# A change to a kernel

A Trainium2 kernel in raw Bass. Each change is traced through the code before it is run; then its result is given, and at the end why.

## The inputs

From the reference program:

~~~python
D_MODEL = 2048
BATCH = 1
SEQ = 512
DEPTH = 2
CHUNK = 64
HEAD_DIM = 64
D_MIX = D_MODEL
A_HEADS = (D_MIX // 2) // HEAD_DIM
A_WIDTH = A_HEADS * HEAD_DIM
A_LEFT_CHUNKS = 8
A_BAND = (A_LEFT_CHUNKS + 1) * CHUNK
MAX_REL_DIST = 128
B_HEADS = (D_MIX - A_WIDTH) // HEAD_DIM
B_WIDTH = B_HEADS * HEAD_DIM
B_KV_HEADS = max(1, B_HEADS // 8)
B_KV_WIDTH = B_KV_HEADS * HEAD_DIM
B_WINDOW = 128
B_BAND_CHUNKS = max(1, B_WINDOW // CHUNK)
B_BAND = B_BAND_CHUNKS * CHUNK
ROPE_THETA = 10000.0
EPS = 1e-6
NEG = -1e30
COL_SIZES = [A_WIDTH, A_WIDTH, A_WIDTH, A_WIDTH, B_WIDTH, B_KV_WIDTH, B_KV_WIDTH, B_WIDTH]
D_IN = sum(COL_SIZES)
SPLITS = [int(v) for v in np.cumsum(COL_SIZES)[:-1]]
kernel_name = "hybrid_chunked_relbias_swa_sink_gated"
_drawn_inputs = setup_inputs
def setup_inputs(seed: int = 0) -> dict:
    key = jax.random.key(seed)
    ks = jax.random.split(key, 8)
    x = jax.random.normal(ks[0], (BATCH, SEQ, D_MODEL), jnp.float32)
    norm_g = 1.0 + 0.02 * jax.random.normal(ks[1], (DEPTH, D_MODEL), jnp.float32)
    w_in = jax.random.normal(ks[2], (DEPTH, D_MODEL, D_IN), jnp.float32) * (D_MODEL ** -0.5)
    a_rel_bias = 0.1 * jax.random.normal(ks[3], (DEPTH, A_HEADS, 2 * MAX_REL_DIST + 1), jnp.float32)
    b_sinks = 0.5 * jax.random.normal(ks[4], (DEPTH, B_HEADS), jnp.float32)
    w_out = jax.random.normal(ks[5], (DEPTH, D_MIX, D_MODEL), jnp.float32) * (D_MIX ** -0.5)
    final_norm_g = 1.0 + 0.02 * jax.random.normal(ks[6], (D_MODEL,), jnp.float32)
    return {"x": x, "norm_g": norm_g, "w_in": w_in, "a_rel_bias": a_rel_bias,
            "b_sinks": b_sinks, "w_out": w_out, "final_norm_g": final_norm_g}
def setup_inputs(seed=0):
    import zlib
    import numpy as np
    out = dict(_drawn_inputs(seed))
    spreads = {}
    factors = {'norm_g': 8.0, 'a_rel_bias': 8.0, 'b_sinks': 8.0, 'final_norm_g': 2.79}
    for name, (base, spread) in spreads.items():
        noise = np.random.default_rng([zlib.crc32(name.encode()), seed]).standard_normal(out[name].shape)
        drawn = base * np.exp(spread * noise) if base else spread * noise
        out[name] = __import__('jax').numpy.asarray(drawn.astype(out[name].dtype))
    for name, factor in factors.items():
        out[name] = (out[name] * factor).astype(out[name].dtype)
    return out
~~~

## The kernel

This version passes the check below. Parts that the changes do not touch are left out, as marked.

~~~python
from contextlib import ExitStack
import numpy as np
import concourse.bass as bass
from concourse import mybir
F32 = mybir.dt.float32
F32R = mybir.dt.float32r
ALU = mybir.AluOpType
ACT = mybir.ActivationFunctionType
P = 128
SEQ = 512
D_MODEL = 2048
DEPTH = 2
HEAD_DIM = 64
CHUNK = 64
# ... lines 15 to 17 left out
REL = 257
EPS = 1e-6
ROPE_THETA = 10000.0
SCALE = HEAD_DIM ** -0.5
NEG = -1e30
LOWEST = 3.0e38
KT = D_MODEL // P
QT = SEQ // P
PAIRS = A_WIDTH // P
PTS = 4
KC = KT // PTS
A_SLOTS = 4 * PAIRS
IN_TILES = (4 * A_WIDTH + 2 * B_WIDTH + 2 * KV_WIDTH) // P
OUT_TILES = D_MODEL // P
TILES = IN_TILES + OUT_TILES
W_PAD = 2
E_A = 8
E_B = 4
E_LAYER = PAIRS * (E_A + E_B)
V_LAYER = PAIRS + 1
ROPES = PAIRS + 1
ROWS_LAYER = 2 * (PAIRS - 1) * (PTS - 1)
PV_A = (6, 11)
PV_B = (5, 7)
TURN_A = tuple(range(2, 2 + E_A))
TURN_B = (2, 3, 5, 6)
# ... lines 44 to 49 stand in the diff
PT_B = 896
PT_COLS = 2 * PT_B
N_CONST = 5
def trunk(nc, xT, w, rb, sinks, gains, cos, sin, eye, flip, ext, xs, out):
    with ExitStack() as ctx:
# ... lines 55 to 58 left out
        def sem(name):
            return ctx.enter_context(nc.semaphore(name))
        act_hi = sb("act_hi", [P, KT, SEQ], F32R)
        act_lo = sb("act_lo", [P, KT, SEQ], F32R)
        xy = sb("xy", [P, KT, SEQ])
        w_raw = sb("w_raw", [P, 2, KT * P])
        w_hi = sb("w_hi", [P, 2, KT * P], F32R)
        w_lo = sb("w_lo", [P, 2, KT * P], F32R)
# ... lines 67 to 73 left out
        probs = sb("probs", [P, 2, SEQ])
        temp = sb("temp", [P, 7, SEQ])
        rstd = sb("rstd", [P, SEQ])
        r_cols = sb("r_cols", [P, QT])
        cos_sb = sb("cos_sb", [P, SEQ])
        sin_sb = sb("sin_sb", [P, SEQ])
        eye_sb = sb("eye_sb", [P, P])
        flip_sb = sb("flip_sb", [P, P])
        ones_sb = sb("ones_sb", [P, P])
        mask_b = sb("mask_b", [P, 192])
        gain_sb = sb("gain_sb", [P, (DEPTH + 1) * KT])
        nsink = sb("nsink", [P, DEPTH * 2 * PAIRS])
        psink = sb("psink", [P, DEPTH * 2 * PAIRS])
        psink_now = sb("psink_now", [P, 2])
        nsink_now = sb("nsink_now", [P, 2])
        eps_sb = sb("eps_sb", [P, 1])
        scrap = sb("scrap", [P, 2])
# ... lines 91 to 95 left out
        t_q, t_k, t_sw, t_ot, t_gate, t_graw, t_cos = (temp[:, i, :] for i in range(7))
        t_v = t_q
        res = [t_q, t_k]
        sq = [t_sw, t_ot]
        acc = [t_graw, t_gate]
        ext_sb = temp[0:2 * PAIRS * DEPTH, 0:2, :].rearrange("p a b -> p (a b)")[:, 0:EXT]
# ... lines 102 to 104 left out
        ps_s = [bank("ps_s0"), bank("ps_s1")]
        ps_t = [bank("ps_t0"), bank("ps_t1")]
        ps_o = [bank("ps_o0"), bank("ps_o1")]
        const_in = sem("const_in")
        gains_in = sem("gains_in")
        const_set = sem("const_set")
        rb_in = sem("rb_in")
        ext_made = sem("ext_made")
# ... lines 113 to 119 stand in the diff
        h_lo_done = sem("h_lo_done")
        w_hi_done = sem("w_hi_done")
        w_lo_done = sem("w_lo_done")
        proj_done = sem("proj_done")
        rows_done = sem("rows_done")
# ... lines 125 to 131 stand in the diff
        sqrt_done = sem("sqrt_done")
        root_done = sem("root_done")
        spread_done = sem("spread_done")
# ... lines 135 to 140 left out
        k_done = sem("k_done")
# ... lines 142 to 161 left out
        y_hi_done = sem("y_hi_done")
        y_lo_done = [sem("y_lo_done0"), sem("y_lo_done1")]
        res_in = [sem("res_in0"), sem("res_in1")]
# ... lines 165 to 170 stand in the diff
        w_v = w.rearrange("n p c -> (n p) c")
        block = ctx.enter_context(nc.Block())
        def tile0(L):
# ... lines 174 to 182 left out
        def chunk(c):
            return slice(c * KC * P, (c + 1) * KC * P)
# ... lines 185 to 188 left out
        def xy_tile(j):
            if isinstance(j, int):
                return xy[:, j, :]
            return xy[:, bass.ds(j, 1), :].rearrange("p o s -> p (o s)")
        def turned_views(kind, pt, ps, e):
            if kind == "a":
                i = e % QT
                first = pt[:, i * P:(i + 1) * P]
                dst = bass.AP(tensor=first.tensor, offset=first.offset,
                              ap=[list(first.ap[0]), [PT_STEP, i + 1], [1, P]])
                return dst, ps[:, 0:(i + 1) * P].rearrange("p (k c) -> p k c", c=P)
            first = e // 2 * PT_B
# ... lines 201 to 208 stand in the diff
        def _(sp):
            def prefetch(T, s):
                sp.wait_ge(w_lo_done, T * PTS + (s + 1) * PTS)
                sp.dma_start(w_raw[:, s % 2, :], w_v[bass.ds(T * P + (s + 2) * P, P), :]).then_inc(w_in[s % 2], 16)
            def load_strips(L, a):
                pair = ext[bass.ds((L * PAIRS + a) * 2, 2), :]
                top = bass.AP(tensor=pair.tensor, offset=pair.offset, ap=[[1, 64], [EXT, 2], [1, SEQ]])
                end = bass.AP(tensor=pair.tensor, offset=pair.offset + 64, ap=[[1, 64], [EXT, 2], [1, SEQ - CHUNK]])
# ... lines 217 to 249 stand in the diff
                load_strips(L, 0)
                with sp.Fori(1, PAIRS) as u:
                    for s in range(4):
                        prefetch(T + u * 4, s)
                    load_strips(L, u)
                for s in range(4):
                    prefetch(T + A_SLOTS, s)
                with sp.Fori(1, PAIRS) as u:
# ... lines 258 to 264 stand in the diff
                    prefetch(T + IN_TILES, s)
# ... lines 266 to 281 stand in the diff
                wh = w_hi[:, n % 2, k * P:(k + 1) * P]
                wl = w_lo[:, n % 2, k * P:(k + 1) * P]
# ... lines 284 to 295 stand in the diff
                    mm = product(ps[:, :], s, k, k == 0, last)
                    if last:
                        mm.then_inc(proj_done, 1)
                if count:
                    mm.then_inc(rows_done, 1)
            def wait_bank(T, s):
                pe.wait_ge(proj_free, T + (s - 1))
            def turn_v(v):
                pe.wait_ge(proj_free, v)
                for t in range(QT):
                    mm = pe.transpose(ps_o[0][:, t * P:(t + 1) * P], t_v[:, t * P:(t + 1) * P], eye_sb[:, :])
                mm.then_inc(v_turned, 1)
            def scores_a(g, v, e0, e):
                h, i = divmod(e, QT)
                if e == 0:
                    pe.wait_ge(q_done, g + 1)
                    pe.wait_ge(k_done, v + 1)
# ... lines 313 to 315 left out
                dst = ps_s[e % 2][:, 0:n]
                qs = q_st[:, h, i * P:(i + 1) * P]
                pe.matmul(dst, qs, k_hi2[:, h, 0:n], start=True, stop=False)
                pe.matmul(dst, qs, k_lo2[:, h, 0:n], start=False, stop=True).then_inc(s_done, 1)
            def turn_a(e0, e):
# ... lines 321 to 327 left out
                mm.then_inc(turned, 1)
# ... lines 329 to 405 left out
            def mean_square(L):
                for src, ready, count in ((acc[1], acc_done[1], L * (KT // 2 - 1) + (KT // 2 - 1)),
                                          (acc[0], acc_done[0], L * (KT // 2) + KT // 2),
                                          (sq[1], sq_done, L * KT + KT)):
                    pe.wait_ge(ready, count)
                    for t in range(QT):
                        mm = pe.matmul(ps_s[0][:, t:t + 1], src[:, t * P:(t + 1) * P], ones_sb[:, 0:1],
# ... lines 413 to 422 stand in the diff
            pe.sem_inc(rows_done, PTS - 1)
# ... lines 424 to 440 stand in the diff
                unit(T + (A_SLOTS + 4), 2, att_b(L, 0, 0), True)
                with pe.Fori(2, PAIRS // 2 + 1) as u:
                    unit(T + (u * 2 + (A_SLOTS + 2)), 2, att_b(L, u - 1, 0), False)
# ... lines 444 to 453 left out
                for pt in range(PTS):
                    attend(last_att, pt)
                    for k, part in passes[pt * n:(pt + 1) * n]:
                        if part == "hi":
                            if k % KC == 0:
                                pe.wait_ge(w_lo_done, O * PTS + (k // KC + 1))
# ... lines 460 to 462 left out
                        mm = pe.matmul(ps_proj[0][:, :], (w_lo if part == "lo of w" else w_hi)[:, 0, k * P:(k + 1) * P],
                                       (act_lo if part == "lo" else act_hi)[:, k, :],
                                       start=k == 0 and part == "hi", stop=False)
                mm.then_inc(part_done, 1)
# ... lines 467 to 470 left out
                for s in range(2):
                    project(O, s, PTS - 1, ks=[KT - 1], ready=y_ready if s == 0 else None)
                with pe.Fori(1, OUT_TILES // 2) as o:
                    for s in range(2):
                        pe.wait_ge(x_ready, L * KT + (o * 2 + (KT + s - 1)))
                        for pt in range(PTS):
# ... lines 477 to 482 stand in the diff
                return nc.scalar.activation(dst, src, ACT.Copy, scale=scale)
            def split_w(T, s, c, part=None):
                if c == 0:
                    act.wait_ge(w_in[s % 2], T * 8 + ((s - s % 2) * 8 + 16))
                if part is not None and c == 0:
                    act.wait_ge(part_done, part + 1)
                if c == (0 if part is None else PTS - 1):
                    act.wait_ge(proj_done, T + s)
                copy(w_hi[:, s % 2, chunk(c)], w_raw[:, s % 2, chunk(c)]).then_inc(w_hi_done, 1)
            def hi_v_a(v):
                act.wait_ge(v_turned, v + 1)
                copy(v_st[:, 0:1024].rearrange("p (t r c) -> p t r c", t=QT, c=64)[:, :, 0::3, :],
                     ps_o[0][:, :].rearrange("p (t r c) -> p t r c", t=QT, c=64)).then_inc(v_hi_done, 1)
            def hi_v_b(v):
                act.wait_ge(v_turned, v + 1)
                for kv in range(2):
                    src = ps_o[0][:, :].rearrange("p (t r c) -> p t r c", t=QT, c=64)[:, :, kv, :]
                    copy(b_v[:, kv, :, 0:64], src)
                    last = copy(b_v[:, kv, :, 128:192], src)
                last.then_inc(v_hi_done, 1)
            def hi_q(src_ready, g, reverse):
                src_ready()
                for h in range(2):
                    rows = slice(64 * h, 64 * h + 64)
                    dst = q_st[rows, h, :].rearrange("p (t c) -> p t c", t=QT)
                    src = t_q[rows, :].rearrange("p (t c) -> p t c", t=QT)
                    last = copy(dst, src[:, :, ::-1] if reverse else src, scale=SCALE)
                last.then_inc(q_hi_done, 1)
            def hi_k(src_ready):
# ... lines 512 to 515 left out
                last.then_inc(k_hi_done, 1)
# ... lines 517 to 545 left out
            def half_out(g, h):
                act.wait_ge(o_done, g * 2 + (h + 1))
                copy(t_ot[64 * h:64 * h + 64, :], ps_o[h][64 - 64 * h:128 - 64 * h, :]).then_inc(o_half, 1)
# ... lines 549 to 551 left out
            def attend(att, p, other=lambda: None):
                kind, g, v, e0, kv = att
                steps, turn, pv = (E_A, TURN_A, PV_A) if kind == "a" else (E_B, TURN_B, PV_B)
# ... lines 555 to 562 left out
            def square(L, j, half, par):
                act.wait_ge(x_ready, L * KT + (j + 1))
                act.wait_ge(acc_done[par], L * (KT // 2 - par) + half)
                nc.scalar.activation(sq[par], xy_tile(j), ACT.Square).then_inc(sq_done, 1)
            def unit(T, L, slots, att, last, nxt, extra=()):
                for s in range(slots):
                    for pt in range(PTS):
# ... lines 570 to 575 left out
                        if p == 1 and att is not None:
                            gate(T, -4 if att[0] == "a" or last == "vb" else -1, att[1])
                        duties(T, L, p, nxt)
                        if p >= slots * PTS - len(extra):
                            extra[p - slots * PTS]()
# ... lines 581 to 589 stand in the diff
                        hi_q(lambda: act.wait_ge(rope_done, L * ROPES + 1), g, False)
                    if p == 14:
                        hi_k(lambda: act.wait_ge(rope_done, L * ROPES + 2))
                if kind == "b":
                    if p == 6:
                        hi_q(lambda: act.wait_ge(rope_done, v), g, False)
            def load_table(column):
                copy(scrap[:, column:column + 1], eps_sb[:, :])
            def root(L):
                act.wait_ge(ms_done, L + 1)
# ... lines 600 to 617 stand in the diff
                        act.wait_ge(proj_done, T + 1)
# ... lines 619 to 639 stand in the diff
                unit(T + (A_SLOTS + 4), L, 2, att_b(L, 0, 0), "vb", ("b", pair_b(L, 1), L * ROPES + 3))
                with act.Fori(2, PAIRS // 2 + 1) as u:
# ... lines 642 to 648 left out
                def hi_y(k):
                    if k % KC == 0 and k // KC < PTS - 1:
                        act.wait_ge(rows_done, L * ROWS_LAYER + (ROWS_LAYER // 2 + k // KC + 1))
                    if k == KT - KC:
                        act.wait_ge(proj_done, O + 1)
                    if k in (0, KT - 2, KT - 1):
                        act.wait_ge(y_done, pair_b(L, PAIRS - 1) + {0: -1, KT - 2: 0, KT - 1: 1}[k])
                    copy(act_hi[:, k, :], xy[:, k, :]).then_inc(y_hi_done, 1)
# ... lines 657 to 678 left out
                square(L + 1, 0, 0, 0)
                with act.Fori(1, OUT_TILES // 2) as o:
                    for s in range(2):
                        for pt in range(PTS):
# ... lines 683 to 690 stand in the diff
                if scale is None:
                    return nc.vector.tensor_tensor(dst, src, hi, ALU.subtract)
                return nc.vector.scalar_tensor_tensor(out=dst, in0=src, scalar=scale, in1=hi, op0=ALU.mult,
                                                      op1=ALU.subtract)
            def split_w(T, s, c):
# ... lines 696 to 701 stand in the diff
                                               op0=ALU.mult, op1=ALU.mult).then_inc(proj_free, 1)
            def swap(T, s, src):
                dve.wait_ge(proj_free, T + (s + 1))
                for r in range(4):
                    last = nc.vector.tensor_copy(t_sw[32 * r:32 * r + 32, :], src[32 * (r ^ 1):32 * (r ^ 1) + 32, :])
                last.then_inc(swapped, 1)
            def lo_q(g, reverse):
                dve.wait_ge(q_hi_done, g + 1)
                for h in range(2):
                    own, other = slice(64 * h, 64 * h + 64), slice(64 - 64 * h, 128 - 64 * h)
                    dst = q_st[other, h, :].rearrange("p (t c) -> p t c", t=QT)
                    hi = q_st[own, h, :].bitcast(F32).rearrange("p (t c) -> p t c", t=QT)
                    src = t_q[own, :].rearrange("p (t c) -> p t c", t=QT)
                    last = low(dst, src[:, :, ::-1] if reverse else src, hi, SCALE)
                last.then_inc(q_done, 1)
            def lo_k(v):
                dve.wait_ge(k_hi_done, v + 1)
                for h in range(2):
                    own = slice(64 * h, 64 * h + 64)
                    for half in range(2):
                        last = low(k_lo2[64 * half:64 * half + 64, h, :], t_k[own, :], k_hi2[own, h, :].bitcast(F32))
                last.then_inc(k_done, 1)
# ... lines 724 to 781 left out
            def gated(g, tile):
                dve.wait_ge(o_sum, g * 2 + 2)
                dve.wait_ge(gate_done, g + 1)
                nc.vector.tensor_tensor(xy_tile(tile), xy_tile(tile), t_gate, ALU.mult).then_inc(y_done, 1)
            def gate(g):
                dve.wait_ge(tanh_done, g + 1)
                nc.vector.scalar_tensor_tensor(out=t_gate, in0=t_gate, scalar=1.0, in1=t_graw, op0=ALU.add,
                                               op1=ALU.mult).then_inc(gate_done, 1)
            def take_sinks(L, b):
                col = (L * PAIRS + b) * 2
                nc.vector.tensor_copy(nsink_now[:, :], nsink[:, bass.ds(col, 2)]).then_inc(sink_copied, 1)
                nc.vector.tensor_copy(psink_now[:, :], psink[:, bass.ds(col, 2)]).then_inc(sink_copied, 1)
                dve.wait_ge(sink_copied, col + 2)
            def attend(att, p, L, ab, tile, other=lambda: None):
                kind, g, v, e0, kv = att
                steps, turn, pv = (E_A, TURN_A, PV_A) if kind == "a" else (E_B, TURN_B, PV_B)
# ... lines 798 to 810 left out
                if p < steps:
                    invert(kind, e0, p, (L * PAIRS + ab) * E_B)
            def duties(T, L, p, nxt):
                kind, g, v, b = nxt
# ... lines 815 to 828 stand in the diff
                        take(T, 1, t_q)
                        lo_q(g, True)
                    if p == 12:
                        take(T, 2, t_k)
# ... lines 833 to 870 left out
            def residual(L, j, half, par, n):
                dve.wait_ge(proj_done, n + 2)
                dve.wait_ge(res_in[par], (L * (OUT_TILES // 2) + half) * 16 + 16)
                nc.vector.tensor_tensor(xy_tile(j), ps_proj[par][:, :], res[par], ALU.add
                                        ).then_inc(x_ready, 1)
                dve.wait_ge(x_ready, L * KT + (KT + 1 + j))
                dve.sem_inc(proj_free, 1)
            def last_residual(L):
                dve.wait_ge(proj_done, tile0(L) + 1)
                dve.wait_ge(res_in[1], L * (OUT_TILES // 2 * 16))
                nc.vector.tensor_tensor(xy[:, KT - 1, :], ps_proj[1][:, :], res[1], ALU.add).then_inc(x_ready, 1)
                dve.wait_ge(x_ready, L * KT + KT)
                dve.sem_inc(proj_free, 1)
            def sum_odd(L, j, half, src=sq[1]):
                dve.wait_ge(sq_done, L * KT + (j + 1))
                if isinstance(half, int) and half == 0:
                    nc.vector.tensor_copy(acc[1], src).then_inc(acc_done[1], 1)
                else:
                    dve.wait_ge(acc_done[1], L * (KT // 2 - 1) + half)
                    nc.vector.tensor_tensor(acc[1], acc[1], src, ALU.add).then_inc(acc_done[1], 1)
            def invert_root(L):
                dve.wait_ge(sqrt_done, L + 1)
                nc.vector.reciprocal(r_cols[:, :], r_cols[:, :]).then_inc(root_done, 1)
            def take_rstd(L):
                dve.wait_ge(spread_done, L + 1)
                nc.vector.tensor_copy(rstd[:, :], ps_s[1][:, :]).then_inc(rstd_done, 1)
                dve.wait_ge(rstd_done, L + 1)
            nc.vector.memset(ones_sb[:, :], 1.0).then_inc(const_set, 1)
            nc.vector.memset(eps_sb[:, :], EPS).then_inc(const_set, 1)
# ... lines 900 to 903 left out
            nc.vector.memset(strips[64:P, :, SEQ - CHUNK:SEQ], NEG).then_inc(const_set, 1)
            with dve.Fori(0, DEPTH) as L:
                T = tile0(L)
# ... lines 907 to 941 stand in the diff
                     ("b0", pair_b(L, 0), L * V_LAYER + PAIRS, 0))
                dve.wait_ge(pads_zero, L + 1)
                carry_wait(dve)
# ... lines 945 to 953 left out
                def lo_y(k):
                    if k % 2:
                        dve.wait_ge(y_hi_done, L * KT + (k + 1))
                        low(act_lo[:, k, :], xy[:, k, :], act_hi[:, k, :].bitcast(F32)).then_inc(y_lo_done[1], 1)
# ... lines 958 to 977 left out
                for first in (True, False):
# ... lines 979 to 988 left out
                    else:
                        with dve.Fori(2, OUT_TILES // 2) as o:
                            body(o)
# ... lines 992 to 1011 stand in the diff
                pool.wait_ge(swapped, r + 1)
# ... lines 1013 to 1034 stand in the diff
                rope(B + 1, t_q, L * ROPES)
                rope(B + 2, t_k, L * ROPES + 1)
                pool.wait_ge(turned, step_b(L, 0))
                carry_wait(pool)
                for c in (0, 256):
                    last = nc.gpsimd.memset(probs[:, :, c:c + CHUNK], 0.0)
                last.then_inc(pads_zero, 1)
                with pool.Fori(1, PAIRS) as b:
                    rope(B + (b * 2 + 2), t_q, L * ROPES + (b + 1))
                for k in range(0, KT, 2):
                    pool.wait_ge(y_hi_done, L * KT + (k + 1))
                    nc.gpsimd.tensor_tensor(act_lo[:, k, :], xy[:, k, :], act_hi[:, k, :].bitcast(F32),
                                            ALU.subtract).then_inc(y_lo_done[0], 1)
# ... lines 1048 to 1053 stand in the diff
    ang = np.arange(SEQ, dtype=f32)[None, :] * inv[:, None]
    c, s = np.cos(ang).astype(f32), np.sin(ang).astype(f32)
    return np.concatenate([c, c, c, c]), np.concatenate([-s, s, -s, s])
# ... lines 1057 to 1069 left out
def kernel(**inputs):
    import concourse.bacc as bacc
    from concourse.bass_utils import run_bass_kernel_spmd
    x, w_in, w_out = inputs["x"], inputs["w_in"], inputs["w_out"]
    w = np.zeros((DEPTH * TILES + W_PAD, P, KT * P), w_in.dtype)
    for layer in range(DEPTH):
        for n in range(TILES):
            src = (w_in[layer][:, tile_columns()[n]:tile_columns()[n] + P] if n < IN_TILES
# ... lines 1078 to 1080 left out
    cos, sin = tables()
    arrays = {
# ... lines 1083 to 1089 left out
        "eye": np.eye(P, dtype=np.float32),
        "flip": np.ascontiguousarray(np.eye(P, dtype=np.float32)[::-1]),
    }
    nc = bacc.Bacc("TRN2", target_bir_lowering=False, num_devices=1)
# ... lines 1094 to 1100 stand in the diff
    return np.ascontiguousarray(r.results[0]["out"].T)[None]
~~~

## The check

Each version is built for the chip and then run in the instruction-level simulator with its race detector on. The run must end, and the outputs must be finite and agree with the reference within bounds. A version can fail by a data race, a semaphore race, a deadlock, NaN or inf, wrong values, a read of memory that it has not written, or a refusal by the build. The simulator fills memory that was never written with NaN and refuses most reads of bytes that still belong to an earlier tile.

## Change 1, to the kernel above

~~~diff
--- before.py
+++ after.py
@@ -44,6 +44,8 @@
 N_SET = 7
 X_TILES = (2, 2, 4, 4, 4)
 X_FIRST = tuple(sum(X_TILES[:c]) for c in range(len(X_TILES)))
+OUT_POOL = (0, 1, 2, 3, 4)
+OUT_DVE = tuple(k for k in range(KT) if k not in OUT_POOL)
 OUT_KS = (range(0, 3), range(3, 6), range(6, 10), range(10, KT - 1))
 EXT = 640
 PT_STEP = 384
@@ -113,7 +115,7 @@
         ext_out = sem("ext_out")
         x_in = [sem(f"x_in{c}") for c in range(len(X_TILES))]
         w_in = [sem("w_in0"), sem("w_in1")]
-        w_first = [sem(f"w_first{c}") for c in range(PTS - 1)] + [w_in[0]]
+        w_first = [[sem(f"w_first{n}_{c}") for c in range(PTS - 1)] + [w_in[n % 2]] for n in range(3)]
         x_ready = sem("x_ready")
         x_stored = sem("x_stored")
         h_hi_done = sem("h_hi_done")
@@ -125,7 +127,6 @@
         part_done = sem("part_done")
         proj_free = sem("proj_free")
         sq_done = sem("sq_done")
-        sq_even_done = sem("sq_even_done")
         nsink_set = sem("nsink_set")
         acc_done = [sem("acc_done0"), sem("acc_done1")]
         ms_done = sem("ms_done")
@@ -165,6 +166,9 @@
         pads_zero = sem("pads_zero")
         sink_copied = sem("sink_copied")
         out_made = sem("out_made")
+        pool_made = sem("pool_made")
+        gained = sem("gained")
+        final_rstd = sem("final_rstd")
         carried = sem("carried")
         out_stored = sem("out_stored")
         xT_v = xT.rearrange("(k p) s -> p k s", p=P)
@@ -201,8 +205,12 @@
             if e % 2 == 0:
                 return pt[:, first:first + 384], ps[:, 0:384]
             return pt[:, first + 384:first + PT_B], ps[:, :]
-        def sq_odd(j):
-            return sq[1] if j % 4 == 3 else probs[:, 0, :]
+        def sq_first(j):
+            if j % 2:
+                return sq[1] if j % 4 == 3 else probs[:, 0, :]
+            return sq[0] if j % 4 == 2 else probs[:, 1, :]
+        def turn(n, c):
+            return c * 2 + n + 1
         def carry_wait(eng):
             eng.sem_inc(carried, 1)
         @block.sync
@@ -217,33 +225,47 @@
                 sp.dma_start(strips[0:64, :, :], top).then_inc(strips_in, 16)
                 sp.dma_start(strips[64:P, :, 0:SEQ - CHUNK], end).then_inc(strips_in, 16)
             def load_residual(L, j, par):
-                sp.dma_start(res[par], xs[bass.ds(L * (KT * P) + j * P, P), :]).then_inc(res_in[par], 16)
+                with sp.If(L < 1):
+                    rows = xT[j * P:(j + 1) * P, :] if isinstance(j, int) else xT[bass.ds(j * P, P), :]
+                    sp.dma_start(res[par], rows).then_inc(res_in[par], 16)
+                with sp.If(L > 0):
+                    sp.dma_start(res[par], xs[bass.ds(j * P, P), :]).then_inc(res_in[par], 16)
             def store_x(L, j):
                 with sp.If(L < DEPTH - 1):
                     sp.wait_ge(x_ready, L * KT + (j + (KT + 1)))
-                    sp.dma_start(xs[bass.ds(L * (KT * P) + (j + KT) * P, P), :], xy_tile(j)).then_inc(x_stored, 16)
-            sp.dma_start(w_raw[:, 0, chunk(0)], w[0][:, chunk(0)]).then_inc(w_first[0], 16)
+                    sp.dma_start(xs[bass.ds(j * P, P), :], xy_tile(j)).then_inc(x_stored, 16)
+            def load_chunk(n, c):
+                sp.dma_start(w_raw[:, n % 2, chunk(c)], w[n][:, chunk(c)]).then_inc(w_first[n][c], 16)
+            def load_x(c):
+                k, n = X_FIRST[c], X_TILES[c]
+                sp.dma_start(xy[:, k:k + n, :], xT_v[:, k:k + n, :]).then_inc(x_in[c], 16)
+            load_chunk(0, 0)
             sp.dma_start(gain_sb[:, :], gains).then_inc(gains_in, 16)
-            for c, (k, n) in enumerate(zip(X_FIRST, X_TILES)):
-                sp.dma_start(xy[:, k:k + n, :], xT_v[:, k:k + n, :]).then_inc(x_in[c], 16)
-                if c + 1 < PTS:
-                    sp.dma_start(w_raw[:, 0, chunk(c + 1)], w[0][:, chunk(c + 1)]).then_inc(w_first[c + 1], 16)
-            for c, n in enumerate(X_TILES):
-                if c == len(X_TILES) - 1:
-                    sp.dma_start(w_raw[:, 1, :], w[1]).then_inc(w_in[1], 16)
-                sp.wait_ge(x_in[c], 16)
-                sp.sem_inc(x_ready, n)
+            load_x(0)
+            load_x(1)
+            load_chunk(1, 0)
+            for c in range(1, PTS):
+                load_chunk(0, c)
+                load_x(c + 1)
+                load_chunk(1, c)
             sp.dma_start(ext_sb[:, EXT - REL:EXT], rb).then_inc(rb_in, 16)
             sink_rows = bass.AP(tensor=sinks.tensor, offset=sinks.offset, ap=[[0, P], [1, DEPTH * 2 * PAIRS]])
             sp.dma_start(psink[:, :], sink_rows).then_inc(const_in, 16)
-            for dst, src in ((cos_sb, cos), (sin_sb, sin), (eye_sb, eye), (flip_sb, flip)):
+            for dst, src in ((eye_sb, eye), (flip_sb, flip)):
+                sp.dma_start(dst[:, :], src).then_inc(const_in, 16)
+            for c, n in enumerate(X_TILES):
+                sp.wait_ge(x_in[c], 16)
+                sp.sem_inc(x_ready, n)
+            for c in range(PTS):
+                sp.wait_ge(w_lo_done, turn(0, c))
+                load_chunk(2, c)
+            for dst, src in ((cos_sb, cos), (sin_sb, sin)):
                 sp.dma_start(dst[:, :], src).then_inc(const_in, 16)
             with sp.Fori(0, DEPTH) as L:
                 T = tile0(L)
-                for s in range(2):
-                    prefetch(T, s)
-                with sp.If(L < 1):
-                    sp.dma_start(xs[0:D_MODEL, :], xT).then_inc(x_stored, 16)
+                with sp.If(L > 0):
+                    prefetch(T, 0)
+                prefetch(T, 1)
                 for s in range(2, 4):
                     prefetch(T, s)
                 sp.wait_ge(ext_out, 16)
@@ -258,7 +280,9 @@
                     for s in range(2):
                         prefetch(T + (u * 2 + (A_SLOTS + 2)), s)
                 sp.wait_ge(q_done, pair_b(L, PAIRS))
-                sp.wait_ge(x_stored, L * (16 * OUT_TILES) + 16)
+                carry_wait(sp)
+                with sp.If(L > 0):
+                    sp.wait_ge(x_stored, 16 * OUT_TILES)
                 for s in range(2):
                     load_residual(L, s, s)
                 for s in range(2):
@@ -266,16 +290,17 @@
                 with sp.Fori(1, OUT_TILES // 2) as o:
                     for s in range(2):
                         sp.wait_ge(x_ready, L * KT + (o * 2 + (s + KT - 1)))
+                        carry_wait(sp)
                         load_residual(L, o * 2 + s, s)
                         store_x(L, o * 2 + (s - 2))
                         prefetch(T + (o * 2 + IN_TILES), s)
                 for s in range(2):
                     store_x(L, OUT_TILES - 2 + s)
-            for k in range(KT):
-                sp.wait_ge(out_made, k + 1)
+            for n, k in enumerate(OUT_DVE):
+                sp.wait_ge(out_made, n + 1)
                 sp.dma_start(out[k * P:(k + 1) * P, :], xy[:, k, :]).then_inc(out_stored, 16)
             sp.wait_ge(out_stored, 16 * KT)
-            sp.wait_ge(x_stored, 16 + (DEPTH - 1) * 16 * OUT_TILES)
+            sp.wait_ge(x_stored, (DEPTH - 1) * 16 * OUT_TILES)
         @block.tensor
         def _(pe):
             def product(dst, n, k, start, stop):
@@ -284,12 +309,12 @@
                 pe.matmul(dst, wh, act_hi[:, k, :], start=start, stop=False)
                 pe.matmul(dst, wh, act_lo[:, k, :], start=False, stop=False)
                 return pe.matmul(dst, wl, act_hi[:, k, :], start=False, stop=stop)
-            def project(T, s, pt, ks=None, ready=None, ps=None, count=False):
+            def project(T, s, pt, ks=None, ready=None, ps=None, count=False, split=None):
                 ps = ps_proj[s % 2] if ps is None else ps
                 ks = range(pt * KC, (pt + 1) * KC) if ks is None else ks
                 for k in ks:
                     if k % KC == 0 or k == ks[0]:
-                        pe.wait_ge(w_lo_done, T * PTS + (s * PTS + k // KC + 1))
+                        pe.wait_ge(w_lo_done, T * PTS + (s * PTS + k // KC + 1) if split is None else split)
                     if ready is not None:
                         ready(k)
                     last = k == KT - 1
@@ -413,10 +438,10 @@
                                        start=src is acc[1] and t == 0, stop=src is sq[1] and t == QT - 1,
                                        skip_group_check=True)
                 mm.then_inc(ms_done, 1)
-            def spread(L):
+            def spread(L, ps=ps_s[1]):
                 pe.wait_ge(root_done, L + 1)
                 for t in range(QT):
-                    mm = pe.matmul(ps_s[1][:, t * P:(t + 1) * P], r_cols[:, t:t + 1].to_broadcast([P, P]), eye_sb[:, :],
+                    mm = pe.matmul(ps[:, t * P:(t + 1) * P], r_cols[:, t:t + 1].to_broadcast([P, P]), eye_sb[:, :],
                                    start=True, stop=True)
                 mm.then_inc(spread_done, 1)
             pe.sem_inc(proj_done, 1)
@@ -424,17 +449,25 @@
             pe.wait_ge(const_set, N_SET)
             with pe.Fori(0, DEPTH) as L:
                 T = tile0(L)
-                for s in range(4):
-                    if s == 3:
-                        wait_bank(T, s)
+                def h_ready(k):
+                    pe.wait_ge(h_lo_done, L * KT + (k + 1))
+                with pe.If(L < 1):
                     for pt in range(PTS):
-                        if s == 2 and pt == 1:
+                        project(T, 0, pt, ready=h_ready, split=turn(0, pt))
+                        project(T, 1, pt, ps=ps_o[1], split=turn(1, pt))
+                with pe.If(L > 0):
+                    for pt in range(PTS):
+                        project(T, 0, pt, ready=h_ready)
+                    for pt in range(PTS):
+                        project(T, 1, pt, ps=ps_o[1])
+                for s in (2, 3):
+                    for pt in range(PTS):
+                        project(T, s, pt, ps=ps_o[0] if s == 2 else None)
+                        if s == 2 and pt == PTS - 1:
+                            mean_square(L)
+                            pe.wait_ge(const_in, 16 * N_CONST)
+                        if s == 3 and pt == 0:
                             spread(L)
-                        project(T, s, pt, ready=(lambda k: pe.wait_ge(h_lo_done, L * KT + (k + 1))) if s == 0 else None,
-                                ps=ps_o[0] if s == 2 else None)
-                    if s == 1:
-                        mean_square(L)
-                        pe.wait_ge(const_in, 16 * N_CONST)
                 with pe.Fori(1, PAIRS) as u:
                     unit(T + u * 4, 4, att_a(L, u - 1), True)
                 unit(T + A_SLOTS, 4, att_a(L, PAIRS - 1), True)
@@ -477,6 +510,7 @@
                             project(O + o * 2, s, pt, count=s == 1 and pt < PTS - 1)
             mean_square(DEPTH)
             spread(DEPTH)
+            spread(DEPTH, ps_t[0])
         @block.scalar
         def _(act):
             def copy(dst, src, scale=1.0):
@@ -581,9 +615,9 @@
             def duties(T, L, p, nxt):
                 kind, g, v = nxt
                 if kind in ("a", "a_first"):
-                    if p == (8 if kind == "a" else 10):
+                    if p == (8 if kind == "a" else 13):
                         hi_q(lambda: act.wait_ge(proj_free, T + 2), g, True)
-                    if p == 13:
+                    if p == (13 if kind == "a" else 14):
                         hi_k(lambda: act.wait_ge(proj_free, T + 3))
                 if kind == "b0":
                     if p == 10:
@@ -600,18 +634,28 @@
                 nc.scalar.activation(r_cols[:, :], ps_s[0][:, 0:QT], ACT.Sqrt, scale=1.0 / D_MODEL,
                                      bias=eps_sb[:, 0:1]).then_inc(sqrt_done, 1)
             act.wait_ge(const_set, N_SET)
+            def split_first(n, c):
+                act.wait_ge(w_first[n][c], 16)
+                copy(w_hi[:, n, chunk(c)], w_raw[:, n, chunk(c)]).then_inc(w_hi_done, 1)
+            def split_second(c):
+                act.wait_ge(w_first[2][c], 32 if c == PTS - 1 else 16)
+                copy(w_hi[:, 0, chunk(c)], w_raw[:, 0, chunk(c)]).then_inc(w_hi_done, 1)
+            def squares_first(js):
+                for j in js:
+                    if j >= 4:
+                        act.wait_ge(acc_done[j % 2], j // 2 - 1)
+                    nc.scalar.activation(sq_first(j), xy[:, j, :], ACT.Square).then_inc(sq_done, 1)
             load_table(0)
             act.wait_ge(gains_in, 16)
-            act.wait_ge(w_first[0], 16)
-            copy(w_hi[:, 0, chunk(0)], w_raw[:, 0, chunk(0)]).then_inc(w_hi_done, 1)
+            split_first(0, 0)
             with act.Fori(0, DEPTH) as L:
                 T = tile0(L)
                 load_table(1)
                 for k in range(KT):
                     if k > 0 and k % KC == 0:
                         with act.If(L < 1):
-                            act.wait_ge(w_first[k // KC], 16)
-                            copy(w_hi[:, 0, chunk(k // KC)], w_raw[:, 0, chunk(k // KC)]).then_inc(w_hi_done, 1)
+                            split_first(1, k // KC - 1)
+                            split_first(0, k // KC)
                     if k % KC == 0 and k // KC < PTS - 1:
                         act.wait_ge(rows_done, L * ROWS_LAYER + (k // KC + 1))
                     if k == KT - KC:
@@ -619,21 +663,26 @@
                     act.wait_ge(x_ready, L * KT + (k + 1))
                     nc.scalar.activation(act_hi[:, k, :], xy[:, k, :], ACT.Copy,
                                          scale=gain_sb[:, bass.ds(L * KT + k, 1)]).then_inc(h_hi_done, 1)
-                for s in range(4):
+                with act.If(L > 0):
+                    for pt in range(PTS):
+                        split_w(T, 1, pt)
+                    square(L, KT - 1, KT // 2 - 1, 1)
+                    for pt in range(PTS):
+                        split_w(T, 2, pt)
+                with act.If(L < 1):
+                    split_first(1, PTS - 1)
+                    squares_first(range(KT // 2))
+                    act.wait_ge(proj_done, 2)
+                    for c in range(PTS):
+                        split_second(c)
+                    squares_first(range(KT // 2, KT))
+                for s in (2, 3):
                     for pt in range(PTS):
                         p = s * PTS + pt
-                        if p == 2 * PTS:
+                        if p == 3 * PTS:
                             root(L)
+                        split_w(T, s + 1, pt)
                         duties(T, L, p, ("a_first", pair_a(L, 0), None))
-                        split_w(T, s + 1, pt)
-                    if s == 0:
-                        with act.If(L > 0):
-                            square(L, KT - 1, KT // 2 - 1, 1)
-                        with act.If(L < 1):
-                            for j in range(1, KT, 2):
-                                if j >= 5:
-                                    act.wait_ge(acc_done[1], j // 2 - 1)
-                                nc.scalar.activation(sq_odd(j), xy[:, j, :], ACT.Square).then_inc(sq_done, 2)
                 with act.Fori(1, PAIRS) as u:
                     unit(T + u * 4, L, 4, att_a(L, u - 1), "va", ("a", pair_a(L, u), None))
                 unit(T + A_SLOTS, L, 4, att_a(L, PAIRS - 1), "va", ("b0", pair_b(L, 0), None))
@@ -683,8 +732,17 @@
                             split_w(O + o * 2, s + 1, pt)
                             if pt == 0:
                                 square(L + 1, o * 2 + (s - 1), o + (s - 1), 1 - s)
+            for k in OUT_POOL:
+                nc.scalar.activation(xy[:, k, :], xy[:, k, :], ACT.Copy,
+                                     scale=gain_sb[:, DEPTH * KT + k:DEPTH * KT + k + 1]).then_inc(gained, 1)
+            nc.scalar.activation(scrap[:, 0:1], eps_sb[:, :], ACT.Sqrt)
             square(DEPTH, OUT_TILES - 1, OUT_TILES // 2 - 1, 1)
             root(DEPTH)
+            act.wait_ge(spread_done, DEPTH + 2)
+            copy(rstd[:, :], ps_t[0][:, :]).then_inc(final_rstd, 1)
+            for n, k in enumerate(OUT_POOL):
+                act.wait_ge(pool_made, n + 1)
+                act.dma_start(out[k * P:(k + 1) * P, :], xy[:, k, :]).then_inc(out_stored, 16)
         @block.vector
         def _(dve):
             def low(dst, src, hi, scale=None):
@@ -696,6 +754,12 @@
                 dve.wait_ge(w_hi_done, T * PTS + (s * PTS + c + 1))
                 low(w_lo[:, s % 2, chunk(c)], w_raw[:, s % 2, chunk(c)],
                     w_hi[:, s % 2, chunk(c)].bitcast(F32)).then_inc(w_lo_done, 1)
+            def split_first(n, c):
+                dve.wait_ge(w_hi_done, turn(n, c))
+                low(w_lo[:, n, chunk(c)], w_raw[:, n, chunk(c)], w_hi[:, n, chunk(c)].bitcast(F32)).then_inc(w_lo_done, 1)
+            def sums_first(js):
+                for j in js:
+                    sum_odd(0, j, j // 2, sq_first(j))
             def take(T, s, dst, scale=1.0, ps=None):
                 dve.wait_ge(proj_done, T + (s + 2))
                 nc.vector.scalar_tensor_tensor(out=dst, in0=(ps or ps_proj[s % 2])[:, :], scalar=scale, in1=rstd[:, :],
@@ -815,14 +879,14 @@
                 if p == PTS and kind in ("a", "b0"):
                     take(T, 0, t_graw, 0.5)
                 if kind == "a_first":
-                    if p == 9:
+                    if p == 13:
                         dve.wait_ge(ext_out, 16)
                         take(T, 0, t_graw, 0.5)
-                        take(T, 1, t_q)
+                        take(T, 1, t_q, ps=ps_o[1])
+                        take(T, 2, t_k, ps=ps_o[0])
+                    if p == 14:
                         lo_q(g, True)
-                    if p == 12:
-                        take(T, 2, t_k, ps=ps_o[0])
-                    if p == 13:
+                    if p == 15:
                         lo_k(v)
                 if kind == "a":
                     if p == 8:
@@ -907,35 +971,46 @@
                 for k in range(KT):
                     if k % KC == 0:
                         with dve.If(L < 1):
-                            split_w(0, 0, k // KC)
+                            if k > 0:
+                                split_first(1, k // KC - 1)
+                            split_first(0, k // KC)
                     if k == KT // 2:
                         with dve.If(L > 0):
                             last_residual(L)
                     dve.wait_ge(h_hi_done, L * KT + (k + 1))
                     low(act_lo[:, k, :], xy[:, k, :], act_hi[:, k, :].bitcast(F32),
                         gain_sb[:, bass.ds(L * KT + k, 1)]).then_inc(h_lo_done, 1)
-                for s in range(4):
+                with dve.If(L < 1):
+                    split_first(1, PTS - 1)
+                    dve.wait_ge(rb_in, 16)
+                    far = bass.AP(tensor=ext_sb.tensor, offset=ext_sb.offset + (EXT - REL),
+                                  ap=[list(ext_sb.ap[0]), [0, EXT - REL]])
+                    nc.vector.tensor_copy(ext_sb[:, 0:EXT - REL], far).then_inc(ext_made, 1)
+                    sums_first(range(1, KT // 2, 2))
+                with dve.If(L > 0):
+                    for pt in range(PTS):
+                        split_w(T, 1, pt)
+                for pt in range(PTS):
+                    split_w(T, 2, pt)
+                with dve.If(L < 1):
+                    sums_first(range(KT // 2 + 1, KT - 2, 2))
+                    dve.wait_ge(const_in, 16 * N_CONST)
+                    nc.vector.tensor_scalar(nsink[:, :], psink[:, :], -1.0, None, ALU.mult).then_inc(nsink_set, 1)
+                    dve.wait_ge(nsink_set, 1)
+                for s in (2, 3):
                     for pt in range(PTS):
                         p = s * PTS + pt
-                        if p == 8:
+                        if p == 3 * PTS:
                             invert_root(L)
-                        if p == 9:
+                        if p == 3 * PTS + 1:
                             take_rstd(L)
                         duties(T, L, p, ("a_first", pair_a(L, 0), L * V_LAYER, None))
                         split_w(T, s + 1, pt)
-                    if s == 0:
-                        with dve.If(L < 1):
-                            dve.wait_ge(rb_in, 16)
-                            far = bass.AP(tensor=ext_sb.tensor, offset=ext_sb.offset + (EXT - REL),
-                                          ap=[list(ext_sb.ap[0]), [0, EXT - REL]])
-                            nc.vector.tensor_copy(ext_sb[:, 0:EXT - REL], far).then_inc(ext_made, 1)
-                            dve.wait_ge(const_in, 16 * N_CONST)
-                            nc.vector.tensor_scalar(nsink[:, :], psink[:, :], -1.0, None, ALU.mult).then_inc(nsink_set, 1)
-                            dve.wait_ge(nsink_set, 1)
-                            for j in range(1, KT - 2, 2):
-                                sum_odd(0, j, j // 2, sq_odd(j))
-                dve.wait_ge(x_stored, L * (16 * OUT_TILES) + 16)
+                dve.wait_ge(k_done, L * V_LAYER + 1)
                 carry_wait(dve)
+                with dve.If(L > 0):
+                    dve.wait_ge(x_stored, 16 * OUT_TILES)
+                    carry_wait(dve)
                 with dve.Fori(1, PAIRS) as u:
                     unit(T + u * 4, L, 4, att_a(L, u - 1), u - 1, u - 1, "va", ("a", pair_a(L, u), L * V_LAYER + u, None))
                 unit(T + A_SLOTS, L, 4, att_a(L, PAIRS - 1), PAIRS - 1, PAIRS - 1, "va",
@@ -992,20 +1067,20 @@
             last_residual(DEPTH)
             invert_root(DEPTH)
             dve.wait_ge(spread_done, DEPTH + 1)
-            for k in range(KT):
+            for k in OUT_DVE:
                 nc.vector.scalar_tensor_tensor(out=xy[:, k, :], in0=xy[:, k, :],
                                                scalar=gain_sb[:, DEPTH * KT + k:DEPTH * KT + k + 1], in1=ps_s[1][:, :],
                                                op0=ALU.mult, op1=ALU.mult).then_inc(out_made, 1)
         @block.gpsimd
         def _(pool):
-            def sum_even(L, j, half):
+            def sum_even(L, j, half, src=sq[0]):
                 pool.wait_ge(sq_done, L * KT + (j + 1))
                 if isinstance(half, int) and half == 0:
                     carry_wait(pool)
-                    nc.gpsimd.tensor_copy(acc[0], sq[0]).then_inc(acc_done[0], 1)
+                    nc.gpsimd.tensor_copy(acc[0], src).then_inc(acc_done[0], 1)
                 else:
                     pool.wait_ge(acc_done[0], L * (KT // 2) + half)
-                    nc.gpsimd.tensor_tensor(acc[0], acc[0], sq[0], ALU.add).then_inc(acc_done[0], 1)
+                    nc.gpsimd.tensor_tensor(acc[0], acc[0], src, ALU.add).then_inc(acc_done[0], 1)
             def rope(n, src, r):
                 pool.wait_ge(proj_free, n + 1)
                 nc.gpsimd.tensor_tensor(t_cos, src, cos_sb[:, :], ALU.mult).then_inc(rope_cos, 1)
@@ -1013,22 +1088,10 @@
                 nc.gpsimd.tensor_tensor(t_sw, t_sw, sin_sb[:, :], ALU.mult).then_inc(rope_cos, 1)
                 pool.wait_ge(rope_cos, r * 2 + 2)
                 nc.gpsimd.tensor_tensor(src, t_cos, t_sw, ALU.add).then_inc(rope_done, 1)
-            for j in range(0, KT, 2):
-                if j in X_FIRST:
-                    pool.wait_ge(x_in[X_FIRST.index(j)], 16)
-                dst = acc[0] if j == 0 else sq[0]
-                if j >= 4:
-                    pool.wait_ge(acc_done[0], j // 2)
-                last = nc.gpsimd.tensor_tensor(dst, xy[:, j, :], xy[:, j, :], ALU.mult)
-                if j == 0:
-                    last.then_inc(acc_done[0], 1)
-                else:
-                    last.then_inc(sq_even_done, 1)
-                    pool.wait_ge(sq_even_done, j // 2)
-                    pool.wait_ge(acc_done[0], j // 2)
-                    nc.gpsimd.tensor_tensor(acc[0], acc[0], sq[0], ALU.add).then_inc(acc_done[0], 1)
             pool.wait_ge(ext_made, 1)
             pool.dma_start(ext, ext_sb[:, :]).then_inc(ext_out, 16)
+            for j in range(0, KT, 2):
+                sum_even(0, j, j // 2, sq_first(j))
             pool.wait_ge(const_in, 16 * N_CONST)
             with pool.Fori(0, DEPTH) as L:
                 B = tile0(L) + A_SLOTS
@@ -1048,6 +1111,10 @@
                 sum_even(L + 1, 0, 0)
                 with pool.Fori(1, OUT_TILES // 2) as o:
                     sum_even(L + 1, o * 2, o)
+            pool.wait_ge(gained, len(OUT_POOL))
+            pool.wait_ge(final_rstd, 1)
+            for k in OUT_POOL:
+                nc.gpsimd.tensor_tensor(xy[:, k, :], xy[:, k, :], rstd[:, :], ALU.mult).then_inc(pool_made, 1)
 def tables():
     f32 = np.float32
     inv = f32(1.0) / (f32(ROPE_THETA) ** (np.arange(0, HEAD_DIM, 2, dtype=f32) / f32(HEAD_DIM)))
@@ -1094,7 +1161,7 @@
     args = [nc.dram_tensor(name, a.shape, mybir.dt.from_np(a.dtype), kind="ExternalInput").ap()
             for name, a in arrays.items()]
     ext = nc.dram_tensor("ext", (DEPTH * 2 * PAIRS, EXT), F32, kind="Internal").ap()
-    xs = nc.dram_tensor("xs", ((DEPTH + 1) * D_MODEL, SEQ), F32, kind="Internal").ap()
+    xs = nc.dram_tensor("xs", (D_MODEL, SEQ), F32, kind="Internal").ap()
     out = nc.dram_tensor("out", (D_MODEL, SEQ), F32, kind="ExternalOutput").ap()
     trunk(nc, *args, ext, xs, out)
     r = run_bass_kernel_spmd(nc, [arrays], core_ids=[0])
~~~

### Trace

**1. Hunks in order.**
- Constants: `OUT_POOL` = tiles 0..4, `OUT_DVE` = 5..15.
- Semaphores: `w_first` becomes 3×4, last entry `w_in[n % 2]`; `sq_even_done` removed; `pool_made`, `gained`, `final_rstd` added.
- `sq_first` (sq[0], sq[1], probs halves), `turn(n, c) = 2c+n+1`.
- SP: residual from `xT` (L=0) or `xs` (L=1); chunked loads of weight tiles 0, 1, 2; `xT`→`xs` copy removed; `x_stored` counts lose 16; stores only `OUT_DVE`.
- PE: slot 1 goes to `ps_o[1]`; slots 0/1 interleaved at L=0; `mean_square` after slot 2; `wait_bank(T, 3)` removed; second final `spread` into `ps_t[0]`.
- ACT: `split_first`, `split_second`, all 16 first squares; final in-place gain on `xy[:, 0..4]`, `rstd` copy, five output DMAs.
- DVE: matching splits, sums, moved `take`s, new `k_done` wait.
- Pool: own squares removed; final multiply by `rstd`.
- Host: `xs` shrinks to 2048 rows.

**2. Interleaved splits at L=0.** ACT order: (0,0), then at k=4 (1,0),(0,1), k=8 (1,1),(0,2), k=12 (1,2),(0,3), then (1,3). These raise `w_hi_done` to 1..8, equal to `turn`: (0,0)=1, (1,0)=2, (0,3)=7, (1,3)=8. DVE follows the same order, so `w_lo_done` matches and PE's `split=turn(n, pt)` names the right chunk. `split_second` gives 9..12, the values `split_w(T, 2, c)` on DVE waits for (2·4+c+1).

**3. Tile 2 into `w_raw[:, 0]`.** Is chunk c overwritten while read? `sp.wait_ge(w_lo_done, turn(0, c))` follows DVE's `low`, which followed ACT's copy; closed. `w_hi[:, 0]` is rewritten after `act.wait_ge(proj_done, 2)`: preset 1 plus slot 0's last matmul. `w_in[0]`: chunk (0,3) gives 16, chunk (2,3) gives 32, issued only after `w_lo_done` 7, hence after ACT's wait for 16. `split_w(T, 4, 0)` wants (4·8+16)=48, supplied by `prefetch(T, 2)`. `w_in[1]`: (1,3) gives 16, `prefetch(T, 1)` 32 after `w_lo_done` 8; `split_w(T, 3, 0)` wants 32. Counts agree.

**4. First squares.** `sq_first`: j=0,4,8,12 → `probs[:, 1]`; 2,6,10,14 → `sq[0]`; 1,5,9,13 → `probs[:, 0]`; 3,7,11,15 → `sq[1]`. Reuse distance is 4. For j=4 the wait is `acc_done[0] >= 1` (j=0 consumed); j=15 waits `acc_done[1] >= 6` (j=11 is the sixth odd). Totals: 8 even, 7 odd, `sq_done` 16, as `mean_square(0)` asks. `sq` and `acc` are `temp` planes 2..5, apart from `ext_sb` in planes 0..1. Cycle test: squares 9 and 11 wait on sums issued before DVE's `split_w(T, 2, ·)`; 13 and 15 wait on sums after it, which need `split_second`, issued before those squares. Pool's `ext_made` comes ahead of DVE's first sums. No cycle.

**5. `const_in`.** psink, eye, flip, cos, sin: five DMAs, only ever waited at 80. The late cos/sin loads need `w_lo_done` 7.

**6. Banks and the removed `wait_bank(T, 3)`.** Slot 0 → `ps_proj[0]`, 1 → `ps_o[1]`, 2 → `ps_o[0]`, 3 → `ps_proj[1]`. At L=0 `ps_proj[1]` has no earlier user. At L=1 its last reader is `last_residual` at k=8, which ends in a wait on `x_ready`; PE's `h_ready(8)` follows it; closed. `ps_o[1]` at L=1: `half_out` on ACT precedes the splits PE waits on; its other readers are left out. `take(T, 1, t_q, ps=ps_o[1])` waits `proj_done >= T+3`. `take` reads `rstd` after `take_rstd` at the same p=13. `t_graw` (= `acc[0]`) is rewritten after `mean_square` through sqrt, root and spread. PE `spread` waits `root_done`; DVE's `invert_root` at p=12 precedes its `split_w(T, 4, 0)` and needs only ACT's `root`, reachable. `hi_q` at p=13 and `lo_q` at p=14 form no cycle.

**7. `xs` and `x_stored`.** Stores at L=0: 14 in the loop plus 2, total 256. Loads at L=1 and DVE's overwrite of `xy` wait 256. Rows reach 15·128+128 = 2048, inside the new shape. With the `xT` copy gone, `xy` at L=0 is read only by ACT squares and DVE `low`, all behind `mean_square`.

**8. The final gain on ACT.** The new loop has no wait in front:
`nc.scalar.activation(xy[:, k, :], xy[:, k, :], ACT.Copy, scale=...)` for k=0..4.
Is `xy[:, k]` written? The last loop trip, o=7, s=1, runs `square(L+1, 14, ...)`, waiting `x_ready >= 2·16+15`; DVE's residuals 0..14 are covered. Is it still read by ACT's own squares of tiles 0..4? `square(2, 14, 7, 0)` waits `acc_done[0] >= 16+7`, after the sums of tiles 0..12, each of which waited `sq_done`; `square(2, 13, 6, 1)` does the same for odd tiles up to 11. Those reads are finished. SP: `store_x` is skipped at L=1. PE reads `act_hi`/`act_lo`, not `xy`. Closed by those `acc_done` waits.

**9. The bare Sqrt.** `nc.scalar.activation(scrap[:, 0:1], eps_sb[:, :], ACT.Sqrt)` writes column 0, last written by `load_table(0)` at the start, which carries no increment. Many incrementing ACT instructions and returning waits lie between; the Trainium skill, "PSUM — Partial Sum Buffer", gives ScalarE a strict FIFO queue. Nothing reads `scrap`. No `bias` is given; the builder's handling is not printed.

**10. Two final spreads.** Both wait `root_done >= 3`. The first raises `spread_done` to 3, DVE's wait, and DVE reads `ps_s[1]`; the second writes `ps_t[0]`, another bank, raising it to 4, ACT's wait `DEPTH + 2`. The Trainium skill, "TensorE: Matmul & The Clock Gate", states that matmuls complete in program order, so 3 and 4 each have one source. Earlier readers of `ps_t[0]` belong to the last attention, which `y_done` closes before the final spreads. `rstd`: its last DVE readers are `take`s of layer 1, ahead of `invert_root(DEPTH)` and the residuals ACT waited on.

**11. Pool tail.** All operands are SBUF. It waits `gained >= 5` and `final_rstd >= 1`, and writes five distinct tiles. ACT's DMA n waits `pool_made >= n+1`; SP's waits `out_made >= n+1`. `out_stored`: 11+5 DMAs = 256, waited once in full. Value: (x·gain)·rstd on both paths.

**12. New `sp.If` blocks.** `load_residual` places DMAs inside `If(L < 1)`/`If(L > 0)`, one taken per trip, so `res_in` counts hold. The preceding waits are followed by `carry_wait(sp)`. In the loop the `res[par]` overwrite follows `x_ready >= 16L+2o+s+15`, residual j−2 of the same parity. `dve.wait_ge(k_done, L·9+1)` is met by its own `lo_k` at p=15. Space does not grow; about nine semaphores are added.

**13. Weighing.** No printed line leaves a certain fault. The riskiest new access is the unguarded in-place gain on `xy[:, 0..4]`, closed by the `x_ready` and `acc_done` waits of `square(L+1, 13/14)`. Next come `ps_o[1]` in its new role, whose attention users are partly left out, and ordering across the new `If` blocks. A pass is expected, with a data race as the likeliest alternative.

Verdict before the run: it passes the check (chance of passing: 62 in 100).

### Result

The version passed the check. It also gave the right result on a Trainium2 chip.

## Why change 1 passed

A near version failed with a data race:

~~~text
PsumBankConflict: PSUM bank conflict (core 0): Activation READ(ps_s1) and the earlier DVE READ(ps_s1) both use PSUM bank 3, partitions 0-31, and nothing orders them: the earlier instruction is DVE instruction #2105 and engine Activation is only synchronized with DVE instructions through #2095.
[cut]
~~~

From that version to this one:

~~~diff
--- before.py
+++ after.py
@@ -45,5 +45,5 @@
 X_TILES = (2, 2, 4, 4, 4)
 X_FIRST = tuple(sum(X_TILES[:c]) for c in range(len(X_TILES)))
-OUT_POOL = (0, 1, 2, 3, 4, 5)
+OUT_POOL = (0, 1, 2, 3, 4)
 OUT_DVE = tuple(k for k in range(KT) if k not in OUT_POOL)
 OUT_KS = (range(0, 3), range(3, 6), range(6, 10), range(10, KT - 1))
@@ -439,8 +439,8 @@
                                        skip_group_check=True)
                 mm.then_inc(ms_done, 1)
-            def spread(L):
+            def spread(L, ps=ps_s[1]):
                 pe.wait_ge(root_done, L + 1)
                 for t in range(QT):
-                    mm = pe.matmul(ps_s[1][:, t * P:(t + 1) * P], r_cols[:, t:t + 1].to_broadcast([P, P]), eye_sb[:, :],
+                    mm = pe.matmul(ps[:, t * P:(t + 1) * P], r_cols[:, t:t + 1].to_broadcast([P, P]), eye_sb[:, :],
                                    start=True, stop=True)
                 mm.then_inc(spread_done, 1)
@@ -511,4 +511,5 @@
             mean_square(DEPTH)
             spread(DEPTH)
+            spread(DEPTH, ps_t[0])
         @block.scalar
         def _(act):
@@ -738,6 +739,6 @@
             square(DEPTH, OUT_TILES - 1, OUT_TILES // 2 - 1, 1)
             root(DEPTH)
-            act.wait_ge(spread_done, DEPTH + 1)
-            copy(rstd[:, :], ps_s[1][:, :]).then_inc(final_rstd, 1)
+            act.wait_ge(spread_done, DEPTH + 2)
+            copy(rstd[:, :], ps_t[0][:, :]).then_inc(final_rstd, 1)
             for n, k in enumerate(OUT_POOL):
                 act.wait_ge(pool_made, n + 1)
~~~

The easiest place to break was the final `rstd`, which two engines now need at once: DVE reads `in1=ps_s[1][:, :]` for the `OUT_DVE` tiles, and ACT copies it into SBUF for Pool, which cannot touch PSUM. In the near version both waited for `spread_done >= DEPTH + 1` = 3 and both read `ps_s[1]`: ACT through `copy(rstd[:, :], ps_s[1][:, :])`, and DVE, likely through that final `scalar_tensor_tensor` loop, which the message identifies only as DVE instruction #2105. No wait joins the two reads, so the message reports Activation READ(ps_s1) against DVE READ(ps_s1) in bank 3.

The rule comes from the Trainium skill, "PSUM — Partial Sum Buffer": two engines on one bank and quadrant at once collide, reads against reads included, and colliding readers mostly get wrong data. The message agrees. The near version on the chip: not run.

This version adds `spread(DEPTH, ps_t[0])`, so PE writes the values into a second bank, and ACT reads them with `copy(rstd[:, :], ps_t[0][:, :])` after `act.wait_ge(spread_done, DEPTH + 2)` = 4, a value only the second spread supplies. Before the change DVE's same read of `ps_s[1]` was safe because no other engine read that bank at the end.

The trace in hindsight. Step 10 decided it: DVE reads `ps_s[1]` at `spread_done` 3, ACT reads `ps_t[0]` at 4. It never stated that two reads of one bank collide, and step 13 ranked the in-place gain as the riskiest access instead.

Step 12's "about nine semaphores are added" holds: `w_first` grows from 3 new ones to 9 and three others are added, which makes nine; `sq_even_done` goes, so the net growth is eight.

Step 7 is false in "read only by ACT squares and DVE `low`": ACT's `nc.scalar.activation(act_hi[:, k, :], xy[:, k, :], ACT.Copy, ...)` reads `xy` too. It does no harm, because `low` waits for its `h_hi_done`.

Step 12 is also false in "The preceding waits are followed by `carry_wait(sp)`" for one wait: `sp.wait_ge(x_stored, 16 * OUT_TILES)` stands after `carry_wait(sp)`, with none between it and the first `load_residual`.

The result settles the doubts over `ps_o[1]`, the new `If` blocks and the bias-free Sqrt of step 9. Steps 6 and 10 rested on left-out attention lines for the earlier users of `ps_o[1]` and `ps_t[0]`; `ext_sb`'s reuse and `tile0` were partly unprinted too.

To carry over. When a change gives a PSUM result a second reading engine, check that the two reads are either ordered by a semaphore or placed in different banks or quadrants; waiting on the same producer orders neither against the other.
